# A change to a kernel

A Trainium2 kernel in raw Bass. Each change is traced through the code before it is run; then its result is given, and at the end why.

## The inputs

From the reference program:

~~~python
D_MODEL = 1024
BATCH = 1
SEQ = 512
DEPTH = 1
PLE_DIM = 256
ATTN_HEADS = 8
ATTN_HEAD_DIM = 64
ATTN_WIDTH = ATTN_HEADS * ATTN_HEAD_DIM
Q_BLOCK = 128
CONV_WIDTH = ATTN_WIDTH
CONV_K = 3
N_BRANCH = 2
PEER_HEADS = 8
PEER_NKEYS = 128
PEER_N_EXPERTS = PEER_NKEYS * PEER_NKEYS
PEER_QDIM = 256
PEER_HALF = PEER_QDIM // 2
PEER_TOPK = 16
TOKEN_CHUNK = 128
EPS = 1e-6
IN_SIZES = [ATTN_WIDTH, ATTN_WIDTH, ATTN_WIDTH, ATTN_HEADS,
            CONV_WIDTH, CONV_WIDTH, CONV_WIDTH, D_MODEL, D_MODEL]
IN_TOTAL = sum(IN_SIZES)
IN_SPLITS = np.cumsum(IN_SIZES)[:-1].tolist()
kernel_name = "fox_shortconv_peer_hybrid"
_drawn_inputs = setup_inputs
def setup_inputs(seed: int = 0) -> dict:
    key = jax.random.key(seed)
    ks = jax.random.split(key, 20)
    D = D_MODEL
    f32 = jnp.float32
    nrm = lambda k, shape, s: jax.random.normal(k, shape, f32) * s
    return {
        "x": nrm(ks[0], (BATCH, SEQ, D), 1.0),
        "p": nrm(ks[1], (DEPTH, BATCH, SEQ, PLE_DIM), 1.0),
        "g_mix": 1.0 + nrm(ks[2], (DEPTH, D), 0.02),
        "w_in": nrm(ks[3], (DEPTH, D, IN_TOTAL), D ** -0.5),
        "b_f": jax.random.uniform(ks[4], (DEPTH, ATTN_HEADS), f32, 1.0, 6.0),
        "conv_w": nrm(ks[5], (DEPTH, CONV_K, CONV_WIDTH), CONV_K ** -0.5),
        "w_branch": nrm(ks[6], (DEPTH, N_BRANCH, ATTN_WIDTH, D), ATTN_WIDTH ** -0.5),
        "w_out": nrm(ks[7], (DEPTH, D, D), D ** -0.5),
        "g_ffn": 1.0 + nrm(ks[8], (DEPTH, D), 0.02),
        "w_peer_q": nrm(ks[9], (DEPTH, D, PEER_HEADS, PEER_QDIM), D ** -0.5),
        "peer_k1": nrm(ks[10], (DEPTH, PEER_HEADS, PEER_NKEYS, PEER_HALF), PEER_HALF ** -0.5),
        "peer_k2": nrm(ks[11], (DEPTH, PEER_HEADS, PEER_NKEYS, PEER_HALF), PEER_HALF ** -0.5),
        "peer_u": nrm(ks[12], (DEPTH, PEER_N_EXPERTS, D), D ** -0.5),
        "peer_v": nrm(ks[13], (DEPTH, PEER_N_EXPERTS, D), PEER_HEADS ** -0.5),
        "g_ple": 1.0 + nrm(ks[14], (DEPTH, D), 0.02),
        "w_ple_gate": nrm(ks[15], (DEPTH, D, D), D ** -0.5),
        "w_ple_proj": nrm(ks[16], (DEPTH, PLE_DIM, D), PLE_DIM ** -0.5),
        "g_final": 1.0 + nrm(ks[17], (D,), 0.02),
    }
def setup_inputs(seed=0):
    import zlib
    import numpy as np
    out = dict(_drawn_inputs(seed))
    spreads = {}
    factors = {'g_ple': 42.925, 'g_final': 8.249}
    for name, (base, spread) in spreads.items():
        noise = np.random.default_rng([zlib.crc32(name.encode()), seed]).standard_normal(out[name].shape)
        drawn = base * np.exp(spread * noise) if base else spread * noise
        out[name] = __import__('jax').numpy.asarray(drawn.astype(out[name].dtype))
    for name, factor in factors.items():
        out[name] = (out[name] * factor).astype(out[name].dtype)
    return out
~~~

## The kernel

This version passes the check below. Parts that the changes do not touch are left out, as marked.

~~~python
from contextlib import ExitStack
import concourse.bass as bass
from concourse import mybir
F32 = mybir.dt.float32
F32R = mybir.dt.float32r
BF16 = mybir.dt.bfloat16
U32 = mybir.dt.uint32
ALU = mybir.AluOpType
ACT = mybir.ActivationFunctionType
AX = mybir.AxisListType
P = 128
T = 512
TT = T // P
D = 1024
DC = D // P
HEADS = 8
PAIRS = HEADS // 2
HD = 64
# ... lines 19 to 21 left out
PH = 8
NK = 128
# ... lines 24 to 30 left out
UW = 1024
U_V = 0
U_MIX = U_V + 4
N_MIX = 5 * PAIRS
U_MERGE = U_MIX + N_MIX
N_MERGE = 3 * DC
U_OUT = U_MERGE + N_MERGE
U_PQ = U_OUT + DC
N_PQ = 2 * PH
U_DENSE = U_PQ + N_PQ
GB = 4
GROUPS = NK // GB
ROUTE_U = 24
GATE_U = 16
EARLY = (ROUTE_U + GATE_U * TT) // GB
U_GATE = U_DENSE + ROUTE_U
U_S0 = U_GATE + GATE_U * TT
U_V0 = U_S0 + GB
U_SV = U_V0 + GB * EARLY
U_PLE = U_DENSE + 2 * NK
N_UNITS = U_PLE + DC + 2
RAW = 4
SL = 8
# ... lines 54 to 62 left out
def peer_block_kernel(nc, xT, pT, stream, w_f, b_f, conv_w, gains, keysT, gate_dram, gelu_dram, outT):
    ctx = ExitStack()
    with ctx:
        def sb(name, shape, dt, where=ctx):
            return where.enter_context(nc.sbuf_tensor(name, shape, dt))
        def sem(name):
            return ctx.enter_context(nc.semaphore(name))
        x = sb("x", [P, DC, T], F32)
        hh = sb("hh", [P, DC, T], F32R)
        hl = sb("hl", [P, DC, T], F32R)
        raw = sb("raw", [P, RAW, UW], F32)
        wh = sb("wh", [P, SL, UW], F32R)
        wl = sb("wl", [P, SL, UW], F32R)
# ... lines 76 to 80 left out
        rstd = sb("rstd", [P, T], F32)
        mix = ExitStack()
        sq = sb("sq", [P, 2, T], F32, mix)
        hf = sb("hf", [P, 2, T], F32, mix)
# ... lines 85 to 92 left out
        probs = sq
        probsT = sb("probsT", [P, T], F32, att)
        c_in = hf[:, 1, :]
        cv = hf[:, 0, :]
# ... lines 97 to 113 left out
        mrg = ExitStack()
        merged = sb("merged", [P, DC, T], F32, mrg)
        sig_a = sb("sig_a", [P, 2, T], F32, mrg)
        sig_c = sb("sig_c", [P, 2, T], F32, mrg)
# ... lines 118 to 131 stand in the diff
        scores = sb("scores", [P, 2, TT, NK], F32, rs)
        cand = sb("cand", [P, PH, TOPK, TOPK], F32, rs)
        v12 = sb("v12", [P, TT, N_PQ, TOPK], F32, rs)
        i12 = sb("i12", [P, TT, N_PQ, TOPK], U32, rs)
        i12b = sb("i12b", [P, N_PQ, TOPK], BF16, rs)
# ... lines 137 to 148 left out
        rt.close()
# ... lines 150 to 157 left out
        sq2 = sb("sq2", [P, 2, T], F32, pl)
        hf2 = sb("hf2", [P, 2, T], F32, pl)
# ... lines 160 to 166 left out
        psum = [ctx.enter_context(nc.psum_tensor(f"bank{b}", [P, T], F32)) for b in range(8)]
        x_in = [sem(f"x_in{i}") for i in range(2)]
        const_in = sem("const_in")
        keys_in = sem("keys_in")
# ... lines 171 to 173 left out
        lo_done = sem("lo_done")
        unit_used = sem("unit_used")
        consts = sem("consts")
        consts2 = sem("consts2")
        sq_ready = sem("sq_ready")
        sq_used = sem("sq_used")
# ... lines 180 to 184 left out
        h_ready = sem("h_ready")
# ... lines 186 to 205 left out
        mg_out = sem("mg_out")
        mh_ready = sem("mh_ready")
        ml_ready = sem("ml_ready")
        wo_out = sem("wo_out")
        pq_out = sem("pq_out")
# ... lines 211 to 216 left out
        chT_out = sem("chT_out")
        hot_ready = sem("hot_ready")
        sc_used = sem("sc_used")
        hot_own = sem("hot_own")
# ... lines 221 to 227 stand in the diff
        gelu_done = sem("gelu_done")
        wcopy = sem("wcopy")
        rows_ready = sem("rows_ready")
        w_done = sem("w_done")
        wsplit = sem("wsplit")
        o_ready = sem("o_ready")
        o_out = sem("o_out")
        pp_split = sem("pp_split")
        ple_sig = sem("ple_sig")
        ple_out = sem("ple_out")
# ... lines 238 to 240 left out
        block = ctx.enter_context(nc.Block())
# ... lines 242 to 250 left out
        @block.sync
        def _(sp):
            for n in range(SL):
                if n >= RAW:
                    sp.wait_ge(lo_done, n - RAW + 1)
                sp.dma_start(raw[:, n % RAW, :], stream[n]).then_inc(raw_in[n % RAW], 16)
            with sp.Fori(1, N_UNITS // SL) as i:
                for u in range(SL):
                    sp.wait_ge(lo_done, SL * i + (u - RAW + 1))
                    sp.dma_start(raw[:, u % RAW, :],
                                 stream[bass.ds(SL * i + u, 1)].rearrange("o p w -> p (o w)")).then_inc(raw_in[u % RAW], 16)
            for n in range(N_UNITS // SL * SL, N_UNITS):
                sp.wait_ge(lo_done, n - RAW + 1)
# ... lines 264 to 268 left out
        @block.gpsimd
        def _(pool):
# ... lines 271 to 285 left out
            def low(u, unit):
                pool.wait_ge(hi_done, unit + 1)
                nc.gpsimd.tensor_tensor(wl[:, u, :], raw[:, u % RAW, :], wh[:, u, :].bitcast(F32),
                                        ALU.subtract).then_inc(lo_done, 1)
            for u in range(SL):
                low(u, u)
            with pool.Fori(1, N_UNITS // SL) as i:
                for u in range(SL):
                    low(u, SL * i + u)
            for n in range(N_UNITS // SL * SL, N_UNITS):
                low(n % SL, n)
        @block.tensor
        def _(pe):
            def three(out, ah, al, bh, bl, start, stop):
                nc.tensor.matmul(out, ah, bh, start=start, stop=False)
                nc.tensor.matmul(out, ah, bl, start=False, stop=False)
# ... lines 302 to 322 stand in the diff
                    pe.wait_ge(h_ready, c + 1)
                    for tt in range(TT):
                        cols = slice(tt * P, (tt + 1) * P)
                        wc = slice((c % 2) * CW, (c % 2 + 1) * CW)
                        last = three(psum[tt][:], hh[:, c, cols], hl[:, c, cols], wh[:, U_V + j, wc], wl[:, U_V + j, wc],
                                     c == 0, c == DC - 1)
                last.then_inc(unit_used, 1)
            for tt in range(TT):
                cols = slice(tt * P, (tt + 1) * P)
                for c in range(DC):
                    last = three(psum[4][:, tt * HEADS:(tt + 1) * HEADS], hh[:, c, cols], hl[:, c, cols],
                                 wf_h[:, c, :], wf_l[:, c, :], c == 0, c == DC - 1)
            last.then_inc(f_ready, 1)
            pe.wait_ge(v_out, 1)
            project(U_MIX, 0)
            project(U_MIX + 1, 1)
            pe.wait_ge(logf_ready, 1)
            for j in range(TT):
                last = nc.tensor.matmul(psum[5][0:HEADS, j * P:T], logf[:, j, :], tri[:, 0:T - j * P],
                                        start=j == 0, stop=j == TT - 1)
            last.then_inc(cum_ready, 1)
            def rows(e):
                return slice(0, HD + 2) if e == 0 else slice(0, P)
            def transposes(g):
# ... lines 347 to 350 left out
                for kj in range(qi + 1):
                    last = nc.tensor.transpose(psum[5][:, kj * P:(kj + 1) * P], probs[:, g % 2, kj * P:(kj + 1) * P], ident[:])
                last.then_inc(pT_ready, 1)
            def values(g):
# ... lines 355 to 359 left out
                for kj in range(qi + 1):
                    last = nc.tensor.matmul(psum[6 + pair % 2][HD * e:HD * (e + 1), qi * P:(qi + 1) * P],
                                            v_sb[:, kj, head * HD:(head + 1) * HD], probsT[:, kj * P:(kj + 1) * P],
                                            start=kj == 0, stop=kj == qi)
                last.then_inc(pv_done, 1)
            m = 2
            for pair in range(PAIRS):
                units = 5 if pair < PAIRS - 1 else 3
                steps = units * DC
                for s in range(2 * TT):
                    for k in range(steps * s // (2 * TT), steps * (s + 1) // (2 * TT)):
# ... lines 371 to 373 left out
                        last = project(U_MIX + mu, mu % 3, c, c + 1)
# ... lines 375 to 392 left out
            for dc in range(DC):
                n, b = U_MERGE + 3 * dc, 4 * (dc % 2)
                if dc >= 2:
                    pe.wait_ge(mg_out, dc - 1)
                elif dc == 0:
# ... lines 398 to 400 left out
                project(n, b)
                project(n + 1, b + 1)
                pe.wait_ge(lo_done, n + 3)
                if dc == 0:
                    pe.wait_ge(pair_out, PAIRS)
                    pe.wait_ge(exp_done, 2 * TT * PAIRS)
                for br, (bh, bl) in enumerate(((attn_h, attn_l), (conv_h, conv_l))):
                    for c in range(CC):
# ... lines 409 to 445 stand in the diff
                    if c == 0:
                        pe.wait_ge(lo_done, lo_needed)
                    cols = slice(c * P, (c + 1) * P)
                    last = three(psum[bank][:], wh[:, slot, cols], wl[:, slot, cols], hh[:, c, :], hl[:, c, :],
                                 c == 0, c == DC - 1)
                if c1 == DC:
                    last.then_inc(unit_used, 1)
# ... lines 453 to 456 left out
            pe.wait_ge(sc_out, N_PQ)
            for u in range(ROUTE_U):
# ... lines 459 to 461 left out
                if u < 2:
                    pe.wait_ge(pq_out, N_PQ)
                else:
                    pe.wait_ge(early_done, u - 1)
                block_scores(u % SL, U_DENSE + u + 1, u % 2)
            for tt in range(TT):
                if CHOSEN_AT[tt] == ROUTE_U:
                    chosen_transposed(tt)
            quads, share = P // QUAD, GATE_U * DC * QUAD // P
            def gates_of(i, first):
                for q in range(quads):
# ... lines 473 to 476 left out
                    for k in range(QUAD):
                        tok = q * QUAD % HB + k
                        for part in range(2):
                            last = nc.tensor.matmul(psum[2 + q % 4][:, k * NK:(k + 1) * NK], hot[:, batch % 2, 0, tok, :],
                                                    hot[:, batch % 2, 1 + part, tok, :], start=part == 0, stop=part == 1)
                    last.then_inc(quad_done, 1)
                    u, c = q * share // DC, q * share % DC
                    if c == 0:
                        pe.wait_ge(early_done, GATE_U * i + (ROUTE_U + u - 1))
                    block_scores(u % SL, U_GATE + GATE_U * i + (u + 1), u % 2, c, c + share)
# ... lines 487 to 490 left out
            def scores_of(first_slot, unit0, blocks_before):
                for j in range(GB):
                    if blocks_before is not None:
                        pe.wait_ge(w_done, blocks_before + (j + 1))
                    block_scores(first_slot + j, unit0 + (j + 1), j)
            def values_of(first_slot, unit0, parity, blocks, outs_before):
                pe.wait_ge(lo_done, unit0 + GB)
                pe.wait_ge(wsplit, blocks)
                for dc in range(DC):
                    if outs_before is not None or dc >= 4:
                        pe.wait_ge(o_out, (0 if outs_before is None else outs_before) + (dc - 3))
                    for j in range(GB):
                        last = three(psum[4 + dc % 4][:], wh[:, first_slot + j, dc * P:(dc + 1) * P],
                                     wl[:, first_slot + j, dc * P:(dc + 1) * P],
                                     act_h[:, parity, j, :], act_l[:, parity, j, :], j == 0, j == GB - 1)
                        if dc == DC - 1:
                            last.then_inc(unit_used, 1)
                    if dc < DC - 1:
                        last.then_inc(o_ready, 1)
            pe.wait_ge(quad_out, T // QUAD)
            pe.wait_ge(early_done, GB * EARLY)
            scores_of(U_S0 % SL, U_S0, None)
            values_of(U_V0 % SL, U_V0, 0, GB, None)
            values_of((U_V0 + GB) % SL, U_V0 + GB, 1, 2 * GB, DC)
            with pe.Fori(1, EARLY // 2) as i:
                for q in range(2):
                    values_of((U_V0 + GB * q) % SL, U_V0 + GB * q + 8 * i, q, GB * (1 + q) + 8 * i, DC * q + 16 * i)
            def turn_of(g, q, i):
                unit0 = U_SV + 2 * GB * (g + q - EARLY - 1)
                scores_of(U_SV % SL, unit0 + 16 * i, GB * (g + q - 1) + 8 * i)
                values_of((U_SV + GB) % SL, unit0 + GB + 16 * i, (g + q - 1) % 2, GB * (g + q) + 8 * i,
                          DC * (g + q - 1) + 16 * i)
            turn_of(EARLY + 1, 0, 0)
            with pe.Fori(0, (GROUPS - EARLY - 2) // 2) as i:
                for q in range(2):
# ... lines 526 to 550 stand in the diff
                act.dma_start(x[:, 4 * i:4 * i + 4, :], xT[4 * i:4 * i + 4].rearrange("c p t -> p c t")).then_inc(x_in[i], 16)
            for dst, src in ((gain, gains), (wf, w_f), (bfb, b_f), (convw, conv_w)):
                act.dma_start(dst[:], src).then_inc(const_in, 16)
            def high(n, turn=None):
                act.wait_ge(raw_in[n % RAW], 16 * (n // RAW + 1) if turn is None else turn)
                nc.scalar.activation(wh[:, n % SL, :], raw[:, n % RAW, :], ACT.Copy).then_inc(hi_done, 1)
            def next_high(n, i=None):
                if i is None:
                    if n + SL < N_UNITS:
                        act.wait_ge(unit_used, n + 1)
                        high(n + SL)
                else:
# ... lines 563 to 587 stand in the diff
                last = nc.scalar.activation(v_sb[:, tt, :], psum[tt][:], ACT.Copy)
            last.then_inc(v_out, 1)
            for n in range(4):
                next_high(U_V + n)
# ... lines 592 to 604 left out
            def mix_out(m):
                act.wait_ge(unit_used, U_MIX + m + 1)
# ... lines 607 to 619 left out
                for e in range(2):
                    r = slice(HD * e, HD * (e + 1))
                    last = nc.scalar.activation(dst[r, pair % 2, e, :], psum[m % 3][r, :], ACT.Copy, scale=scale)
                last.then_inc(mix_act, 1)
            mix_out(0)
            next_high(U_MIX)
            mix_out(1)
            next_high(U_MIX + 1)
# ... lines 628 to 636 left out
            for pair in range(PAIRS):
                units = 5 if pair < PAIRS - 1 else 3
                steps = units * DC
                for s in range(2 * TT):
                    for k in range(steps * s // (2 * TT), steps * (s + 1) // (2 * TT)):
# ... lines 642 to 646 left out
                        if k % DC == DC - 1:
                            next_high(U_MIX + mu)
# ... lines 649 to 660 left out
            for dc in range(DC):
                b = 4 * (dc % 2)
                for k, buf in enumerate((sig_a, sig_c)):
                    act.wait_ge(unit_used, U_MERGE + 3 * dc + k + 1)
                    if dc >= 2:
                        act.wait_ge(mg_out, dc - 1)
                    elif dc == 0:
                        act.wait_ge(pv_done, 2 * TT * PAIRS)
                        act.wait_ge(mix_dve, by_dve(len(MIX)))
                    nc.scalar.activation(buf[:, dc % 2, :], psum[b + k][:], ACT.Sigmoid).then_inc(sig_done, 1)
                    next_high(U_MERGE + 3 * dc + k)
                next_high(U_MERGE + 3 * dc + 2)
            for c in range(DC):
                if c == 0:
# ... lines 675 to 682 stand in the diff
                    act.wait_ge(sc_used, n - 1)
                nc.scalar.activation(scores[:, n % 2], psum[2 + n % 2][:].rearrange("p (t n) -> p t n", t=TT),
                                     ACT.Copy).then_inc(sc_out, 1)
            for n in range(N_PQ):
                act.wait_ge(unit_used, U_PQ + n + 1)
                if n >= 2:
                    act.wait_ge(sc_ready, n - 1)
                nc.scalar.activation(qT[:, n % 2, :], psum[n % 2][:], ACT.Copy).then_inc(pq_out, 1)
                next_high(U_PQ + n)
# ... lines 692 to 713 stand in the diff
                    chunk, k = divmod(q, GT // QUAD)
                    act.wait_ge(quad_done, quads * i + (q + 1))
                    if k == 0 and not (first and chunk < 2):
                        act.wait_ge(stage_out[chunk % 2], 32 * i + 16 * (chunk // 2))
                    nc.scalar.activation(stage[:, chunk % 2, :, QUAD * k:QUAD * (k + 1)].rearrange("p a t -> p t a"),
# ... lines 719 to 731 stand in the diff
                        dst = gate_dram[chunk] if first else gate_dram[bass.ds((P // GT) * i + chunk, 1)].rearrange("o b a t -> (o b) a t")
                        act.dma_start(dst, stage[:, chunk % 2]).then_inc(stage_out[chunk % 2], 16)
            gates_of(0, True)
            with act.Fori(1, TT) as i:
# ... lines 736 to 742 stand in the diff
                act.dma_start(gelu_in[:, parity], gelu_dram[blocks].rearrange("a b t -> b a t")).then_inc(gelu_back[parity], 16)
            def gelus(unit0, i=None):
                for j in range(GB):
                    act.wait_ge(unit_used, unit0 + (j + 1) if i is None else 16 * i + (unit0 + (j + 1)))
                    nc.scalar.activation(psum[j][:], psum[j][:], ACT.Gelu).then_inc(gelu_done, 1)
                    next_high(unit0 + j, None if i is None else (16, i))
            def highs_after(unit0, i=None):
                for j in range(GB):
                    next_high(unit0 + j, None if i is None else (16, i))
# ... lines 752 to 755 left out
            with act.Fori(0, (EARLY - 2) // 2) as i:
                for q in range(2):
# ... lines 758 to 760 left out
                    for j in range(GB):
                        next_high(U_V0 + GB * q + j, (8, i))
            for q in range(2):
                g = EARLY - 2 + q
                act.wait_ge(w_done, GB * (g + 1))
                load_gates(q, slice(GB * (g + 2), GB * (g + 3)))
                highs_after(U_V0 + GB * g)
            def turn_of(g, q, i):
                unit0 = U_SV + 2 * GB * (g + q - EARLY - 1)
                gelus(unit0, i)
                if i is None:
# ... lines 772 to 776 left out
                highs_after(unit0 + GB, i)
            turn_of(EARLY + 1, 0, None)
            with act.Fori(0, (GROUPS - EARLY - 2) // 2 - 1) as i:
                for q in range(2):
                    turn_of(EARLY + 2, q, i)
            for g in (GROUPS - 2, GROUPS - 1):
                unit0 = U_SV + 2 * GB * (g - EARLY - 1)
                gelus(unit0)
                if g == GROUPS - 2:
                    act.wait_ge(w_done, GB * g)
                    load_gates((g + 1) % 2, slice(GB * (g + 1), GB * (g + 2)))
                highs_after(unit0 + GB)
# ... lines 789 to 795 stand in the diff
                act.wait_ge(unit_used, U_PLE + 5 * (dc // 4) + dc % 4 + 2)
# ... lines 797 to 803 stand in the diff
            def mark(ins):
                chain[0] += 1
                ins.then_inc(dve_own, 1)
# ... lines 807 to 820 stand in the diff
                link(nc.vector.reciprocal(rstd[:], rstd[:]))
                if k == 3:
                    for c in range(DC):
                        nc.vector.scalar_tensor_tensor(out=outb[:, c, :], in0=x[:, c, :], scalar=gain[:, k, c:c + 1],
                                                       in1=rstd[:], op0=ALU.mult, op1=ALU.mult).then_inc(out_ready, 1)
                    return
                for c in range(DC + 1):
                    if c < DC:
                        if c >= 2:
                            dve.wait_ge(h_ready, DC * k + c - 1)
                        nc.vector.scalar_tensor_tensor(out=hfb[:, c % 2, :], in0=x[:, c, :], scalar=gain[:, k, c:c + 1],
                                                       in1=rstd[:], op0=ALU.mult, op1=ALU.mult).then_inc(hf_ready, 1)
                    if c >= 1:
                        dve.wait_ge(hf_ready, DC * k + c)
                        dve.wait_ge(hh_ready, DC * k + c)
                        nc.vector.tensor_tensor(hl[:, c - 1, :], hfb[:, (c - 1) % 2, :], hh[:, c - 1, :].bitcast(F32),
                                                ALU.subtract).then_inc(h_ready, 1)
# ... lines 838 to 842 left out
            nc.vector.memset(z[:, 0:TAPS - 1], 0.0)
            link(nc.vector.memset(ka[HD:HD + 2, :, 0, :], 1.0))
            dve.wait_ge(const_in, 64)
# ... lines 846 to 852 stand in the diff
            link(nc.vector.tensor_scalar(fe[:], fz[:], -1.0, None, ALU.mult))
            nc.vector.tensor_tensor(fa[:], fz[:], fe[:], ALU.max).then_inc(f_abs, 1)
            link(nc.vector.tensor_scalar(fz[:], fz[:], 0.0, None, ALU.min))
# ... lines 856 to 860 left out
            def mix_out(m):
                kind, pair = MIX[m], (m - 2) // 5
                dve.wait_ge(unit_used, U_MIX + m + 1)
                if kind == "x":
# ... lines 865 to 868 left out
                    for tap in (1, 0):
                        link(nc.vector.scalar_tensor_tensor(out=cv, in0=z[:, tap:tap + T], scalar=convw[:, tap, pair:pair + 1],
                                                            in1=cv, op0=ALU.mult, op1=ALU.add))
# ... lines 872 to 876 left out
            def pair_done(pair):
                dve.wait_ge(pv_done, 2 * TT * (pair + 1))
                bank = psum[6 + pair % 2]
                link(nc.vector.tensor_copy(attn_h[:, pair, :], bank[:]))
                nc.vector.tensor_tensor(attn_l[:, pair, :], bank[:], attn_h[:, pair, :].bitcast(F32),
                                        ALU.subtract).then_inc(pair_out, 1)
            m = 2
            for pair in range(PAIRS):
                units = 5 if pair < PAIRS - 1 else 3
                steps = units * DC
                for s in range(2 * TT):
# ... lines 888 to 893 left out
                    bank = psum[3 + g % 2]
                    diag = bank[:, qi * P:(qi + 1) * P]
                    dve.wait_ge(logits_ready, g + 1)
                    link(nc.vector.tensor_tensor(diag, diag, mask[:], ALU.add))
                    nc.vector.tensor_reduce(nmax[:, g % 2:g % 2 + 1], bank[:, 0:(qi + 1) * P], AX.X, ALU.max,
# ... lines 899 to 907 left out
            for dc in range(DC):
                b = 4 * (dc % 2)
                dve.wait_ge(unit_used, U_MERGE + 3 * dc + 3)
# ... lines 911 to 913 left out
                nc.vector.tensor_tensor(merged[:, dc, :], sig_a[:, dc % 2, :], sig_c[:, dc % 2, :], ALU.add).then_inc(mg_out, 1)
            for c in range(DC):
                dve.wait_ge(mg_out, c + 1)
                dve.wait_ge(mh_ready, c + 1)
                nc.vector.tensor_tensor(hl[:, c, :], merged[:, c, :], hh[:, c, :].bitcast(F32), ALU.subtract).then_inc(ml_ready, 1)
# ... lines 919 to 925 stand in the diff
                    for k, (values, vals, idx) in enumerate(rows):
                        if step:
                            dve.wait_ge(dve_own, own[k])
                        half = slice(0, 8) if step < 3 else slice(8, 16)
                        if step in (0, 3):
                            mark(nc.vector.max(vals[:, half], values))
                        elif step in (1, 4):
                            mark(nc.vector.max_index(idx[:, half], vals[:, half], values))
                        else:
                            mark(nc.vector.match_replace(values, vals[:, half], values, MASKED))
                        own[k] = chain[0]
            for n in range(N_PQ):
# ... lines 938 to 941 left out
            for tt in range(TT):
                vv = v12[:, tt].rearrange("p (h s) k -> p h s k", s=2)
                link(nc.vector.tensor_tensor(cand[:], vv[:, :, 0, :].unsqueeze(3).to_broadcast([P, PH, TOPK, TOPK]),
                                             vv[:, :, 1, :].unsqueeze(2).to_broadcast([P, PH, TOPK, TOPK]), ALU.add))
# ... lines 946 to 957 left out
                for side in range(2):
                    if side == 0 and tt >= 2:
                        dve.wait_ge(chT_ready, 3 * (tt - 1))
                    elif side == 1:
# ... lines 962 to 967 left out
                    nc.vector.tensor_reduce(chosen[:, tt % 2, side, :], onehot[:], AX.X, ALU.add).then_inc(chosen_ready, 1)
                dve.wait_ge(gexp, tt + 1)
                link(nc.vector.tensor_reduce(gsum[:, 0, :], top[:], AX.X, ALU.add))
# ... lines 971 to 981 left out
            def one_hots(buf, batch, first):
# ... lines 983 to 986 left out
                first_key = hot[:, buf, 2].bitcast(F32)
                nc.vector.tensor_tensor(hot[:, buf, 2], keys_b, i1T[:, at].unsqueeze(2).to_broadcast([P, HB, NK]),
                                        ALU.is_equal).then_inc(hot_own, 1)
                nc.vector.tensor_tensor(hot[:, buf, 0], keys_b, i2T[:, at].unsqueeze(2).to_broadcast([P, HB, NK]), ALU.is_equal)
                dve.wait_ge(hot_own, 2 * batch + 1)
                nc.vector.tensor_tensor(hot[:, buf, 1], first_key,
                                        gT_h[:, at].bitcast(F32).unsqueeze(2).to_broadcast([P, HB, NK]), ALU.mult).then_inc(hot_own, 1)
                dve.wait_ge(hot_own, 2 * batch + 2)
                nc.vector.tensor_tensor(hot[:, buf, 2], first_key,
# ... lines 996 to 1001 left out
            def weigh(parity, blocks, gate_turn, early_turn, buffer_free):
                for j in range(GB):
                    if early_turn is None:
                        dve.wait_ge(gelu_done, blocks + (j + 1 - GB * EARLY))
# ... lines 1006 to 1008 left out
                    if j == 0:
                        dve.wait_ge(gate_in[parity], gate_turn)
                        if early_turn is not None:
                            dve.wait_ge(gelu_back[parity], early_turn)
                        if buffer_free is not None:
                            dve.wait_ge(unit_used, buffer_free)
                    nc.vector.tensor_tensor(wt[:, j % 2, :].rearrange("p (c t) -> p c t", c=CH),
                                            gelu.rearrange("p (c t) -> p c t", c=CH), gate[:, parity, :, j, :],
                                            ALU.mult).then_inc(w_done, 1)
                    dve.wait_ge(w_done, blocks + (j + 1))
                    nc.vector.tensor_copy(act_h[:, parity, j, :], wt[:, j % 2, :]).then_inc(wcopy, 1)
# ... lines 1020 to 1032 stand in the diff
            add_values(0, U_V0)
            with dve.Fori(0, (EARLY - 2) // 2) as i:
                for q in range(2):
                    g = 1 + q
                    weigh((g + 1) % 2, GB * (g + 1) + 8 * i, 16 * i + 32, 16 * i + 32, 8 * i + (U_V0 + GB * g))
                    add_values(SENT * g + 2 * SENT * i, U_V0 + GB * g + 8 * i)
            g = EARLY - 1
            weigh(0, GB * EARLY, 16 * (EARLY // 2 + 1), None, U_V0 + GB * g)
            add_values(SENT * g, U_V0 + GB * g)
            def turn_of(g, q, i):
                unit0 = U_SV + 2 * GB * (g + q - EARLY - 1)
                weigh((g + q) % 2, GB * (g + q) + 8 * i, 16 * ((g + q) // 2 + 1) + 16 * i, None, None)
                add_values(SENT * (g + q - 1) + 2 * SENT * i, unit0 + GB + 16 * i)
            turn_of(EARLY + 1, 0, 0)
# ... lines 1047 to 1064 stand in the diff
        return w.reshape(k // P, P, n // P, P).transpose(2, 1, 0, 3).reshape(n // P, P, -1)
    q, k, v, _, B, C, xc, ga, gc = np.split(w_in, np.cumsum([CW, CW, CW, HEADS, CW, CW, CW, D]), axis=1)
    vt = v.reshape(4, 2, P, CW).transpose(0, 2, 1, 3).reshape(4, P, UW)
    parts = {n: tiles(a) for n, a in (("q", q), ("k", k), ("C", C), ("x", xc), ("B", B))}
# ... lines 1069 to 1075 left out
    for dc in range(DC):
        units += [ga[dc], gc[dc], branches[dc]]
    units += list(tiles(w_out))
    units += list(tiles(w_peer_q.reshape(D, N_PQ * P)))
    u = peer_u.reshape(NK, NK, DC, P).transpose(0, 3, 2, 1).reshape(NK, P, UW)
    v = peer_v.reshape(NK, NK, D)
    group = [slice(GB * g, GB * g + GB) for g in range(GROUPS)]
    units += list(u[:GB * (EARLY + 1)])
    units += list(v[:GB * EARLY])
    for g in range(EARLY + 1, GROUPS):
# ... lines 1086 to 1088 left out
    emb = w_ple_proj.reshape(2, P, 2, 4, P).transpose(2, 1, 3, 0, 4).reshape(2, P, UW)
    for half in range(2):
        units += [emb[half]] + list(gate[4 * half:4 * half + 4])
    return np.stack(units)
def kernel(**inputs):
# ... lines 1094 to 1098 left out
    arrays = {
# ... lines 1100 to 1107 left out
        "keysT": np.stack([a["peer_k1"][0], a["peer_k2"][0]], axis=1).reshape(N_PQ, NK, P).transpose(2, 0, 1),
# ... lines 1109 to 1113 left out
    gelu_dram = nc.dram_tensor("gelu_dram", (GB * EARLY, P, T), F32, kind="Internal").ap()
    outT = nc.dram_tensor("outT", (DC, P, T), F32, kind="ExternalOutput").ap()
    peer_block_kernel(nc, gate_dram=gate_dram, gelu_dram=gelu_dram, outT=outT, **args)
    r = run_bass_kernel_spmd(nc, [arrays], core_ids=[0])
    return r.results[0]["outT"].reshape(D, T).T.reshape(1, T, D)
~~~

## The check

Each version is built for the chip and then run in the instruction-level simulator with its race detector on. The run must end, and the outputs must be finite and agree with the reference within bounds. A version can fail by a data race, a semaphore race, a deadlock, NaN or inf, wrong values, a read of memory that it has not written, or a refusal by the build. The simulator fills memory that was never written with NaN and refuses most reads of bytes that still belong to an earlier tile.

## Change 1, to the kernel above

~~~diff
--- before.py
+++ after.py
@@ -118,14 +118,14 @@
         mrg.close()
         mix.close()
         rt = ExitStack()
-        sq1 = sb("sq1", [P, 2, T], F32, rt)
-        hf1 = sb("hf1", [P, 2, T], F32, rt)
+        gout = sb("gout", [P, 4, T], F32, rt)
+        sq1 = gout[:, 0:2, :]
+        hf1 = gout[:, 2:4, :]
         i1T = sb("i1T", [P, T], F32, rt)
         i2T = sb("i2T", [P, T], F32, rt)
         gT = sb("gT", [P, T], F32, rt)
         gT_h = sb("gT_h", [P, T], F32R, rt)
         gT_l = sb("gT_l", [P, T], F32R, rt)
-        gout = sq1
         rs = ExitStack()
         keys = sb("keys", [P, N_PQ, NK], F32, rs)
         qT = hf1
@@ -221,7 +221,7 @@
         quad_done = sem("quad_done")
         quad_out = sem("quad_out")
         stage_out = [sem(f"stage_out{i}") for i in range(2)]
-        gelu_out = [sem(f"gelu_out{i}") for i in range(2)]
+        gelu_out = [sem(f"gelu_out{i}") for i in range(4)]
         early_done = sem("early_done")
         gelu_back = [sem(f"gelu_back{i}") for i in range(2)]
         gate_in = [sem(f"gate_in{i}") for i in range(2)]
@@ -302,21 +302,28 @@
                 return nc.tensor.matmul(out, al, bh, start=False, stop=stop)
             def w(part, n, c):
                 return part[:, n % SL, c * P:(c + 1) * P]
-            def project(n, bank, c0=0, c1=DC, h_from=None):
+            def project(n, bank, c0=0, c1=DC):
                 for c in range(c0, c1):
                     if c == 0:
                         pe.wait_ge(lo_done, n + 1)
-                    if h_from is not None:
-                        pe.wait_ge(h_ready, h_from + c + 1)
                     last = three(psum[bank][:], w(wh, n, c), w(wl, n, c), hh[:, c, :], hl[:, c, :], c == 0, c == DC - 1)
                 if c1 == DC:
                     last.then_inc(unit_used, 1)
                 return last
-            def norm_sums(k, sqb):
+            def project_pair(n, bank, chunks_ready, before):
+                pe.wait_ge(lo_done, n + 2)
+                for c in range(DC):
+                    pe.wait_ge(chunks_ready, before + c + 1)
+                    for k in range(2):
+                        last = three(psum[bank + k][:], w(wh, n + k, c), w(wl, n + k, c), hh[:, c, :], hl[:, c, :],
+                                     c == 0, c == DC - 1)
+                        if c == DC - 1:
+                            last.then_inc(unit_used, 1)
+            def norm_sums(k):
                 pe.wait_ge(sq_used, DC * (k + 1))
                 nc.tensor.matmul(psum[NORM_BANK[k]][:], ones[:], rstd[:], start=True, stop=True).then_inc(sum_ready, 1)
             pe.wait_ge(consts2, 5)
-            norm_sums(0, sq)
+            norm_sums(0)
             for j in range(4):
                 pe.wait_ge(lo_done, U_V + j + 1)
                 for c in (2 * j, 2 * j + 1):
@@ -409,37 +416,30 @@
                         last = three(psum[b + 2 + br][:], w(wh, n + 2, br * CC + c), w(wl, n + 2, br * CC + c),
                                      bh[:, c, :], bl[:, c, :], c == 0, c == CC - 1)
                 last.then_inc(unit_used, 1)
-            for dc in range(DC):
+            pe.wait_ge(mg_out, DC)
+            project_pair(U_OUT, 0, ml_ready, 0)
+            for dc in range(2, DC):
                 if dc >= 4:
                     pe.wait_ge(wo_out, dc - 3)
-                elif dc == 0:
-                    pe.wait_ge(mg_out, DC)
-                for c in range(DC):
-                    if c == 0:
-                        pe.wait_ge(lo_done, U_OUT + dc + 1)
-                    if dc == 0:
-                        pe.wait_ge(ml_ready, c + 1)
-                    n = U_OUT + dc
-                    last = three(psum[dc % 4][:], w(wh, n, c), w(wl, n, c), hh[:, c, :], hl[:, c, :], c == 0, c == DC - 1)
-                last.then_inc(unit_used, 1)
-            norm_sums(1, sq1)
-            pe.wait_ge(keys_in, 16)
+                project(U_OUT + dc, dc % 4)
+            norm_sums(1)
             def score(n):
                 pe.wait_ge(pq_out, n + 1)
+                if n == 0:
+                    pe.wait_ge(keys_in, 16)
                 if n >= 2:
                     pe.wait_ge(sc_out, n - 1)
                 for tt in range(TT):
                     last = nc.tensor.matmul(psum[2 + n % 2][:, tt * NK:(tt + 1) * NK], qT[:, n % 2, tt * P:(tt + 1) * P],
                                             keys[:, n, :], start=True, stop=True)
                 last.then_inc(sc_ready, 1)
-            for n in range(N_PQ):
-                if n == 0:
-                    pe.wait_ge(wo_out, DC)
-                if n >= 2:
-                    pe.wait_ge(pq_out, n - 1)
-                project(U_PQ + n, n % 2, h_from=DC if n == 0 else None)
-                if n >= 1:
-                    score(n - 1)
+            pe.wait_ge(wo_out, DC)
+            project_pair(U_PQ, 0, h_ready, DC)
+            score(0)
+            for n in range(2, N_PQ):
+                pe.wait_ge(pq_out, n - 1)
+                project(U_PQ + n, n % 2)
+                score(n - 1)
             score(N_PQ - 1)
             def block_scores(slot, lo_needed, bank, c0=0, c1=DC):
                 for c in range(c0, c1):
@@ -526,25 +526,26 @@
                     turn_of(EARLY + 2, q, i)
             values_of((U_PLE - GB) % SL, U_PLE - GB, (GROUPS - 1) % 2, NK, DC * (GROUPS - 1))
             pe.wait_ge(w_done, NK)
-            norm_sums(2, sq2)
             pe.wait_ge(pp_split, 4)
-            pe.wait_ge(o_out, DC * GROUPS)
             for half in range(2):
                 emb = U_PLE + 5 * half
                 pe.wait_ge(lo_done, emb + 1)
                 for k4 in range(4):
                     if half == 1:
                         pe.wait_ge(ple_out, k4 + 1)
+                    elif k4 >= 2:
+                        pe.wait_ge(o_out, DC * (GROUPS - 1) + k4 + 3)
                     for k in range(2):
                         last = three(psum[2 + k4][:], w(wh, emb, 2 * k4 + k), w(wl, emb, 2 * k4 + k),
                                      pt_h[:, k, :], pt_l[:, k, :], k == 0, k == 1)
                 last.then_inc(unit_used, 1)
-                for k4 in range(4):
-                    dc = 4 * half + k4
-                    if dc >= 2:
-                        pe.wait_ge(ple_out, dc - 1)
-                    project(emb + 1 + k4, dc % 2, h_from=2 * DC if dc == 0 else None)
-            norm_sums(3, sq2)
+                if half == 0:
+                    norm_sums(2)
+                    project_pair(emb + 1, 0, h_ready, 2 * DC)
+                for dc in range(2 if half == 0 else 4, 4 * half + 4):
+                    pe.wait_ge(ple_out, dc - 1)
+                    project(emb + 1 + dc % 4, dc % 2)
+            norm_sums(3)
         @block.scalar
         def _(act):
             for i in range(2):
@@ -563,25 +564,27 @@
                     step, i = i
                     act.wait_ge(unit_used, step * i + (n + 1))
                     high(n + SL, 16 * step // RAW * i + 16 * ((n + SL) // RAW + 1))
-            def norm(k, sqb, hfb, x_sem, x_base, ahead=None):
-                for c in range(DC):
-                    if ahead is not None:
-                        next_high(ahead + c)
-                    if c >= 2:
-                        act.wait_ge(sq_used, DC * k + c - 1)
-                    if k == 0:
-                        act.wait_ge(x_in[c // 4], 16)
-                    else:
-                        act.wait_ge(x_sem, x_base + c + 1)
-                    nc.scalar.activation(sqb[:, c % 2, :], x[:, c, :], ACT.Square).then_inc(sq_ready, 1)
+            def square(k, sqb, c):
+                if c >= 2:
+                    act.wait_ge(sq_used, DC * k + c - 1)
+                nc.scalar.activation(sqb[:, c % 2, :], x[:, c, :], ACT.Square).then_inc(sq_ready, 1)
+            def norm(k, hfb, highs=()):
                 act.wait_ge(var_ready, k + 1)
                 nc.scalar.activation(rstd[:], rstd[:], ACT.Sqrt).then_inc(std_ready, 1)
                 if k < 3:
                     for c in range(DC):
                         act.wait_ge(hf_ready, DC * k + c + 1)
                         nc.scalar.activation(hh[:, c, :], hfb[:, c % 2, :], ACT.Copy).then_inc(hh_ready, 1)
-            norm(0, sq, hf, None, 0)
-            for n in range(SL):
+                        for after, n in highs:
+                            if after == c:
+                                high(n)
+            for c in range(DC):
+                act.wait_ge(x_in[c // 4], 16)
+                square(0, sq, c)
+                if c in (3, 5):
+                    high(c // 2 - 1)
+            norm(0, hf, highs=((1, 2), (3, 3), (5, 4)))
+            for n in range(5, SL):
                 high(n)
             act.wait_ge(unit_used, U_V + 4)
             for tt in range(TT):
@@ -675,8 +678,12 @@
                     act.wait_ge(unit_used, U_OUT)
                 act.wait_ge(mg_out, c + 1)
                 nc.scalar.activation(hh[:, c, :], merged[:, c, :], ACT.Copy).then_inc(mh_ready, 1)
-            norm(1, sq1, hf1, wo_out, 0, ahead=U_OUT)
             act.dma_start(keys[:], keysT).then_inc(keys_in, 16)
+            for c in range(DC):
+                act.wait_ge(wo_out, c + 1)
+                square(1, sq1, c)
+                next_high(U_OUT + c)
+            norm(1, hf1)
             def score_out(n):
                 act.wait_ge(sc_ready, n + 1)
                 if n >= 2:
@@ -692,22 +699,22 @@
                 if n >= 1:
                     score_out(n - 1)
             score_out(N_PQ - 1)
-            def early_gelu(par, used, before):
+            def early_gelu(bank, buf, used, before):
                 act.wait_ge(unit_used, used)
                 if before is not None:
-                    act.wait_ge(gelu_out[par], before)
-                nc.scalar.activation(gout[:, par, :], psum[par][:], ACT.Gelu).then_inc(early_done, 1)
-            def store_gelu(par, done, block):
+                    act.wait_ge(gelu_out[buf], before)
+                nc.scalar.activation(gout[:, buf, :], psum[bank][:], ACT.Gelu).then_inc(early_done, 1)
+            def store_gelu(buf, done, block):
                 act.wait_ge(early_done, done)
-                act.dma_start(gelu_dram[block], gout[:, par, :]).then_inc(gelu_out[par], 16)
+                act.dma_start(gelu_dram[block], gout[:, buf, :]).then_inc(gelu_out[buf], 16)
             for u in range(ROUTE_U):
                 for tt in range(TT):
                     if EXP_AT[tt] == u:
                         act.wait_ge(top_ready, tt + 1)
                         nc.scalar.activation(top[:], top[:], ACT.Exp).then_inc(gexp, 1)
-                early_gelu(u % 2, U_DENSE + u + 1, 16 * (u // 2) if u >= 2 else None)
+                early_gelu(u % 2, u % 4, U_DENSE + u + 1, 16 * (u // 4) if u >= 4 else None)
                 next_high(U_DENSE + u)
-                store_gelu(u % 2, u + 1, u)
+                store_gelu(u % 4, u + 1, u)
             quads = P // QUAD
             def gates_of(i, first):
                 for q in range(quads):
@@ -719,13 +726,13 @@
                                          psum[2 + q % 4][:].rearrange("p (t a) -> p t a", t=QUAD), ACT.Copy).then_inc(quad_out, 1)
                     if q % (quads // GATE_U) == quads // GATE_U - 1:
                         u = q // (quads // GATE_U)
-                        early_gelu(u % 2, U_GATE + GATE_U * i + (u + 1),
-                                   16 * (ROUTE_U // 2) + 16 * (GATE_U // 2) * i + 16 * (u // 2))
+                        early_gelu(u % 2, u % 4, U_GATE + GATE_U * i + (u + 1),
+                                   16 * (ROUTE_U // 4) + 16 * (GATE_U // 4) * i + 16 * (u // 4))
                         if first:
                             next_high(U_GATE + u)
                         else:
                             next_high(U_GATE + u, (GATE_U, i))
-                        store_gelu(u % 2, GATE_U * i + (ROUTE_U + u + 1),
+                        store_gelu(u % 4, GATE_U * i + (ROUTE_U + u + 1),
                                    ROUTE_U + u if first else bass.ds(GATE_U * i + (ROUTE_U + u), 1))
                     if k == GT // QUAD - 1:
                         act.wait_ge(quad_out, quads * i + (q + 1))
@@ -736,7 +743,8 @@
                 gates_of(i, False)
             for par in range(2):
                 act.wait_ge(stage_out[par], 16 * (CH // 2))
-                act.wait_ge(gelu_out[par], 16 * (GB * EARLY // 2))
+            for buf in range(4):
+                act.wait_ge(gelu_out[buf], 16 * (GB * EARLY // 4))
             def load_gates(parity, blocks):
                 act.dma_start(gate[:, parity], gate_dram[:, :, blocks, :].rearrange("c b a t -> b c a t")).then_inc(gate_in[parity], 16)
             def load_gelus(parity, blocks):
@@ -789,7 +797,10 @@
             highs_after(U_PLE - GB)
             act.wait_ge(w_done, NK)
             act.dma_start(pt[:], pT).then_inc(p_in, 16)
-            norm(2, sq2, hf2, o_out, DC * (GROUPS - 1))
+            for c in range(DC):
+                act.wait_ge(o_out, DC * (GROUPS - 1) + c + 1)
+                square(2, sq2, c)
+            norm(2, hf2)
             next_high(U_PLE)
             next_high(U_PLE + 1)
             for dc in range(DC):
@@ -797,7 +808,12 @@
                 if dc >= 2:
                     act.wait_ge(ple_out, dc - 1)
                 nc.scalar.activation(sg[:, dc % 2, :], psum[dc % 2][:], ACT.Sigmoid).then_inc(ple_sig, 1)
-            norm(3, sq2, None, ple_out, 0)
+                if dc >= 1:
+                    act.wait_ge(ple_out, dc)
+                    square(3, sq2, dc - 1)
+            act.wait_ge(ple_out, DC)
+            square(3, sq2, DC - 1)
+            norm(3, None)
         @block.vector
         def _(dve):
             chain = [0]
@@ -807,14 +823,14 @@
             def link(ins):
                 mark(ins)
                 dve.wait_ge(dve_own, chain[0])
-            def norm(k, sqb, hfb):
-                for c in range(DC):
-                    dve.wait_ge(sq_ready, DC * k + c + 1)
-                    if c == 0:
-                        nc.vector.tensor_copy(rstd[:], sqb[:, 0, :]).then_inc(sq_used, 1)
-                    else:
-                        dve.wait_ge(sq_used, DC * k + c)
-                        nc.vector.tensor_tensor(rstd[:], rstd[:], sqb[:, c % 2, :], ALU.add).then_inc(sq_used, 1)
+            def add_square(k, sqb, c):
+                dve.wait_ge(sq_ready, DC * k + c + 1)
+                if c == 0:
+                    nc.vector.tensor_copy(rstd[:], sqb[:, 0, :]).then_inc(sq_used, 1)
+                else:
+                    dve.wait_ge(sq_used, DC * k + c)
+                    nc.vector.tensor_tensor(rstd[:], rstd[:], sqb[:, c % 2, :], ALU.add).then_inc(sq_used, 1)
+            def norm(k, hfb):
                 dve.wait_ge(sum_ready, k + 1)
                 nc.vector.tensor_scalar(rstd[:], psum[NORM_BANK[k]][:], 1.0 / D, EPS, ALU.mult, ALU.add).then_inc(var_ready, 1)
                 dve.wait_ge(std_ready, k + 1)
@@ -846,7 +862,9 @@
             link(nc.vector.tensor_copy(wf_h[:], wf[:]))
             link(nc.vector.tensor_tensor(wf_l[:], wf[:], wf_h[:].bitcast(F32), ALU.subtract))
             nc.vector.memset(nmax[:], 0.0).then_inc(rows_ready, 1)
-            norm(0, sq, hf)
+            for c in range(DC):
+                add_square(0, sq, c)
+            norm(0, hf)
             dve.wait_ge(f_ready, 1)
             link(nc.vector.tensor_tensor(fz[:], psum[4][:, 0:TT * HEADS].rearrange("p (t h) -> p t h", t=TT),
                                          bfb[:].unsqueeze(1).to_broadcast([P, TT, HEADS]), ALU.add))
@@ -919,7 +937,10 @@
             for dc in range(DC):
                 dve.wait_ge(unit_used, U_OUT + dc + 1)
                 nc.vector.tensor_tensor(x[:, dc, :], psum[dc % 4][:], x[:, dc, :], ALU.add).then_inc(wo_out, 1)
-            norm(1, sq1, hf1)
+                if dc >= 1:
+                    add_square(1, sq1, dc - 1)
+            add_square(1, sq1, DC - 1)
+            norm(1, hf1)
             def best(rows):
                 own = [0] * len(rows)
                 for step in range(5):
@@ -1020,13 +1041,15 @@
                     dve.wait_ge(wcopy, blocks + (j + 1))
                     nc.vector.tensor_tensor(act_l[:, parity, j, :], wt[:, j % 2, :], act_h[:, parity, j, :].bitcast(F32),
                                             ALU.subtract).then_inc(wsplit, 1)
-            def add_values(outs, unit0):
+            def add_values(outs, unit0, squares=False):
                 for dc in range(DC):
                     if dc < DC - 1:
                         dve.wait_ge(o_ready, outs + (dc + 1))
                     else:
                         dve.wait_ge(unit_used, unit0 + GB)
                     nc.vector.tensor_tensor(x[:, dc, :], psum[4 + dc % 4][:], x[:, dc, :], ALU.add).then_inc(o_out, 1)
+                    if squares and dc >= 1:
+                        add_square(2, sq2, dc - 1)
             SENT = DC - 1
             weigh(0, 0, 16, 16, None)
             weigh(1, GB, 16, 16, None)
@@ -1047,18 +1070,22 @@
             with dve.Fori(0, (GROUPS - EARLY - 2) // 2) as i:
                 for q in range(2):
                     turn_of(EARLY + 2, q, i)
-            add_values(SENT * (GROUPS - 1), U_PLE - GB)
             dve.wait_ge(p_in, 16)
             for k in range(2):
                 nc.vector.tensor_copy(pt_h[:, k, :], pt[:, k, :]).then_inc(pp_split, 1)
                 dve.wait_ge(pp_split, 2 * k + 1)
                 nc.vector.tensor_tensor(pt_l[:, k, :], pt[:, k, :], pt_h[:, k, :].bitcast(F32), ALU.subtract).then_inc(pp_split, 1)
-            norm(2, sq2, hf2)
+            add_values(SENT * (GROUPS - 1), U_PLE - GB, squares=True)
+            add_square(2, sq2, DC - 1)
+            norm(2, hf2)
             for dc in range(DC):
                 dve.wait_ge(ple_sig, dc + 1)
                 link(nc.vector.tensor_tensor(upd[:, dc % 2, :], psum[2 + dc % 4][:], sg[:, dc % 2, :], ALU.mult))
                 nc.vector.tensor_tensor(x[:, dc, :], x[:, dc, :], upd[:, dc % 2, :], ALU.add).then_inc(ple_out, 1)
-            norm(3, sq2, None)
+                if dc >= 1:
+                    add_square(3, sq2, dc - 1)
+            add_square(3, sq2, DC - 1)
+            norm(3, None)
 def weight_stream(np, w_in, w_branch, w_out, w_peer_q, peer_u, peer_v, w_ple_gate, w_ple_proj):
     def tiles(w):
         k, n = w.shape
~~~

### Trace

1. The hunks in order.
 - Buffers: `gout` becomes `[P, 4, T]`, with `sq1` and `hf1` as its slices, so `qT = hf1` is a slice of it too.
 - `gelu_out` goes from 2 to 4 semaphores.
 - PE: `project` loses `h_from`, `project_pair` is new (banks 0 and 1, two units), and `norm_sums` loses an argument.
 - PE: U_OUT and U_PQ start with a pair, and the `keys_in` wait moves into `score(0)`.
 - PE tail: the wait for all `o_out` is split, and `norm_sums(2)` moves after the half-0 embedding matmuls.
 - ACT: `square` is split out of `norm`, and the first `high` calls interleave with norm 0.
 - ACT: the `keys` DMA moves earlier, `early_gelu`/`store_gelu` use 4 buffers, and the squares of norm 3 are spread out.
 - DVE: `add_square` is split out. In the tail, the `p_in` wait and the `pt` split move before the last `add_values`.

2. Buffers. The old `sq1` and `hf1` are 4096 bytes per partition each, and `gout` is 8192, so every later offset stays put. Slicing an AP again is already done by `vv[:, :, 0, :]`. `gout[:, 2]` and `gout[:, 3]` are `qT`. The first write there is u = 2, after ACT has passed `score_out(N_PQ - 1)`, whose `act.wait_ge(sc_ready, n + 1)` shows that PE read `qT` for the last time. Closed.

3. Do the four-buffer counts match? At u = 4 the wait is `gelu_out[0] >= 16`, the store of u = 0. At u = 23 it is 16*5 on buffer 3. At gate i = 0, u = 0 it is 16*6, the six route stores of buffer 0. At i = 3, u = 15 it is 96 + 192 + 48 = 336, that is 21 stores. The end wants 16*22 per buffer, and GB*EARLY = 88 = 4*22. One store per semaphore is in flight. The counts agree.

4. ACT start. `c in (3, 5)` gives `high(0)` and `high(1)`; `highs` gives 2, 3, 4, and the tail 5 to 7, so `hi_done` stays in unit order. `high(4)` needs a second load into raw slot 0, which waits `lo_done >= 1`, fed by `high(0)`. No cycle in the printed lines.

5. U_OUT. `project_pair(U_OUT, 0, ml_ready, 0)` waits `lo_done` U_OUT + 2; both units were raised in the merge loop. Banks 0 and 1 hold separate groups, so `first_mm` of one does not clear the other (the Trainium skill's PSUM page makes the cleared region one bank). At dc = 4, bank 0 is guarded by `wo_out >= 1`. DVE at dc = 1 waits `sq_ready` 9, which ACT gives after `wo_out` 1. At dc = 7 it waits 15, and ACT's square 6 needs `sq_used` 13, added at dc = 5. These close.

6. Can the earlier `keys` DMA hit live bytes? It follows `act.wait_ge(unit_used, U_OUT)` and `mg_out` 8, so the merge matmuls' reads of `attn_*` and `conv_*` are over. DVE may still read `merged`. `keys` starts 18 KiB (8 + 5*2) past the start of `mix`. Whether `merged` lies beyond it depends on lines left out, so this stays unknown.

7. U_PQ. After the pair, ACT copies `qT` slots 0 and 1, giving `pq_out` 1 and 2; PE's `score(0)` needs `pq_out` 1 and `keys_in`. At n = 2, `pq_out >= 1` frees bank 0; `score(1)` follows. At n = 15, `pq_out >= 14` frees bank 1. The counts match the ACT loop.

8. PE tail banks. The half-0 embedding writes banks 2 to 5. For k4 = 2 the wait is o_out 248 + 5, so dc = 4 of bank 4 has been read; for k4 = 3 it is 248 + 6, bank 5. Banks 2 and 3 are covered by `w_done` NK. Counts are right. `NORM_BANK` is left out.

9. The DVE tail order changes. Is the new `dve.wait_ge(p_in, 16)` reachable before the last `add_values`? The DVE loop `turn_of(EARLY + 2, q, i)` runs g = 24 to 31 (EARLY = 22, GROUPS = 32), and each turn adds the values of group g - 1. After it, `o_out` is 31*8 = 248 and all 128 `w_done` are given. DVE then stops at `p_in`; the values of group 31 have not been added.

10. Who gives `p_in`? ACT, by `act.dma_start(pt[:], pT).then_inc(p_in, 16)`. In front of it on ACT stand `highs_after(U_PLE - GB)` and `act.wait_ge(w_done, NK)`. `highs_after` calls `next_high(U_PLE - 4 + j)` with `i` None. The test `n + SL < N_UNITS` is U_PLE + 4 + j < U_PLE + 10, true for all j = 0 to 3. So ACT executes `act.wait_ge(unit_used, n + 1)`, first with U_PLE - 3. The unit arithmetic holds: U_SV = U_DENSE + 180, and nine turns of 8 units end at U_DENSE + 252 = U_PLE - 4.

11. Who brings `unit_used` to U_PLE - 3? Before the last group it stands at U_PLE - 4. The next increment is in PE's `values_of((U_PLE - GB) % SL, U_PLE - GB, ..., NK, DC * (GROUPS - 1))`, and only under `if dc == DC - 1:`, the eighth output chunk. PE's waits there are `o_out >= 248 + (dc - 3)`. For dc = 0 to 3 these are at most 248, met. For dc = 4 it is 249.

12. Who gives `o_out` 249? Only `add_values`, and its call for the last group stands after the `p_in` wait: `add_values(SENT * (GROUPS - 1), U_PLE - GB, squares=True)`. Does any other instruction increment `o_out` or `p_in`? None printed does; gpsimd's printed loop only makes the low parts, and SP's printed loops only load units. So the cycle is:
 - DVE waits on `p_in`, held by ACT.
 - ACT waits on `unit_used` U_PLE - 3, held by PE at dc = 7.
 - PE waits at dc = 4 on `o_out` 249, held by DVE.
 In the old order the `add_values` call came first, so `o_out` reached 256, the units were released and `p_in` followed. Each engine executes its waits in program order, so no timing escapes this.

13. The remaining tail, briefly. `add_square(2, sq2, dc - 1)` needs ACT's `square(2, ...)`, which also stands after the `pt` DMA, so it would start only after the same block. Norm 3 squares follow `ple_out` dc and PE's next bank waits on `ple_out` dc - 1, with no cycle of their own. None of these is reached.

14. Weighing. The `keys` placement of step 6 is an unresolved possibility. The cycle of steps 9 to 12 is certain on every schedule, because it hangs on exact counts (248 against 249, and U_PLE - 4 against U_PLE - 3). The Trainium skill's hang page names an unsatisfiable set of semaphore waits as a usual cause, and this is one. The forecast is that the run stops in the last value group.

Verdict before the run: it deadlocks (chance of passing: 3 in 100).

### Result

The version deadlocked.

~~~text
DeadlockException: Deadlock detected!
simulate(): machine quiescent with 49 timeline(s) still parked — deadlock:
  core 0 I-10809: parked on SemWait { wait: SyncWait { sync_type: semaphore, id: 104, ant_name: Some("p_in"), wait_mode: sem_ge_imm, wait_value: Some(16), wait_reg: None }, receive_overhead_ns: 7 }
  core 0 I-142: parked on SemWait { wait: SyncWait { sync_type: semaphore, id: 110, ant_name: Some("lo_done"), wait_mode: sem_ge_imm, wait_value: Some(333), wait_reg: None }, receive_overhead_ns: 0 }
  core 0 I-220: parked on SemWait { wait: SyncWait { sync_type: semaphore, id: 109, ant_name: Some("hi_done"), wait_mode: sem_ge_reg, wait_value: None, wait_reg: Some("Pool_tmp_217") }, receive_overhead_ns: 35 }
[cut]
~~~

## Trying a fix

Steps 10 to 12 found it: `p_in` at 16 is their wait. `lo_done` 333 is SP's for unit 336; unit 332 = U_PLE + 4 awaits `unit_used` 325. A repair must run `add_values` first, and delay its squares until `o_out` 252 frees PE's dc = 7.

~~~diff
--- before.py
+++ after.py
@@ -1049,6 +1049,6 @@
                         dve.wait_ge(unit_used, unit0 + GB)
                     nc.vector.tensor_tensor(x[:, dc, :], psum[4 + dc % 4][:], x[:, dc, :], ALU.add).then_inc(o_out, 1)
-                    if squares and dc >= 1:
-                        add_square(2, sq2, dc - 1)
+                    if squares and dc >= 3:
+                        add_square(2, sq2, dc - 3)
             SENT = DC - 1
             weigh(0, 0, 16, 16, None)
@@ -1071,4 +1071,5 @@
                 for q in range(2):
                     turn_of(EARLY + 2, q, i)
+            add_values(SENT * (GROUPS - 1), U_PLE - GB, squares=True)
             dve.wait_ge(p_in, 16)
             for k in range(2):
@@ -1076,6 +1077,6 @@
                 dve.wait_ge(pp_split, 2 * k + 1)
                 nc.vector.tensor_tensor(pt_l[:, k, :], pt[:, k, :], pt_h[:, k, :].bitcast(F32), ALU.subtract).then_inc(pp_split, 1)
-            add_values(SENT * (GROUPS - 1), U_PLE - GB, squares=True)
-            add_square(2, sq2, DC - 1)
+            for c in range(DC - 3, DC):
+                add_square(2, sq2, c)
             norm(2, hf2)
             for dc in range(DC):
~~~

DVE gives `o_out` 252 before its first wait on a square, so PE reaches dc = 7 and releases the units, and ACT loads `pt` and starts squaring. With the old lag of one, PE would stop at 251. Squares 0 to 4 run inside `add_values`, 5 to 7 after the split: eight in all. ACT's buffer order is unchanged. The main risk is `NORM_BANK`, left out: its third bank must not lie in 2 to 5, now filled by the embedding. Chance of passing: 84 in 100.

The patched version passed the check.

The run confirms that the cycle is gone; the patched version was not run on a chip. The patch cures the fault. It gives up the early `pt` split and moves the `add_square` calls of squares 5 and 6 behind the `add_values` call; that of square 7 already stood there. "A repair must run `add_values` first" is too strong: moving ACT's `highs_after(U_PLE - GB)` behind the `pt` DMA and the square loop would also break the cycle. No run tested the lag alone.

## Why change 1 failed

The rule is in the code's own counts: the increment that a wait needs must not stand, on its own queue, behind work that the waiting engine has yet to release. Before the change, the last `add_values` preceded the `p_in` wait and had no squares inside it, which protected these lines. The Trainium skill's hang page lists unsatisfiable semaphore waits as a cause of hangs, so a chip would hang too.

The trace in hindsight. The forecast was right, and steps 9 to 12 decided it; their counts hold. Recounted: U_PLE is 328, N_UNITS 338, and each `gelu_out` ends at 16*22.

Step 6 left the earlier `keys` DMA open because the layout rested on left-out lines. The patched version keeps that placement and passes, so the simulator has no objection there; this settles nothing about the chip. Step 8 left `NORM_BANK` open, and the patched version keeps that use as well.

Step 13's remark on the norm 2 squares mattered for the repair: they still stand behind `highs_after` on ACT, so the patched version lets DVE wait for the first one only after the add that gives `o_out` 252.

To carry over. When a wait on one engine is moved ahead of work that other engines consume, walk every instruction in front of the matching increment on its own queue, and check whether any of them needs that postponed work, directly or through other engines.
